# A change to a kernel

A Trainium2 kernel in raw Bass. Each change is traced through the code before it is run; then its result is given, and at the end why.

## The inputs

From the reference program:

~~~python
D_MODEL = 1024
BATCH = 1
SEQ = 512
DEPTH = 2
N_MIXERS = 2
N_A_LAYERS = (DEPTH + 1) // 2
N_B_LAYERS = DEPTH // 2
DIL_CONFIGS = ((128, 1), (512, 4), (2048, 16))
N_GROUPS = len(DIL_CONFIGS)
A_HEADS = 8
A_HEAD_DIM = 128
A_WIDTH = A_HEADS * A_HEAD_DIM
A_QKV_COLS = 3 * N_GROUPS * A_WIDTH
B_HEADS = 8
Q_LORA = 256
KV_LORA = 128
NOPE_DIM = 128
ROPE_DIM = 64
V_DIM = 128
QK_DIM = NOPE_DIM + ROPE_DIM
B_IN_COLS = Q_LORA + KV_LORA + ROPE_DIM
D_FF = 4 * D_MODEL
ROPE_THETA = 10000.0
EPS = 1e-6
Q_BLOCK = 128
NEG_FILL = -1e30
DEPTH_2 = 1
D_MIX = D_MODEL
D_ATTN = D_MIX // 2
D_LRU = D_MIX - D_ATTN
HEAD_DIM = 64
V_DIM_2 = 2 * HEAD_DIM
N_ATTN_HEADS = D_ATTN // V_DIM_2
N_LRU_BLOCKS = 8
LRU_BLOCK = D_LRU // N_LRU_BLOCKS
CONV_WIDTH = 4
CONV_PAD = (CONV_WIDTH // 2, CONV_WIDTH - 1 - CONV_WIDTH // 2)
LRU_C = 8.0
MIX_IN = 3 * D_ATTN + 2 * D_LRU
D_FF_2 = ((8 * D_MODEL // 3 + 127) // 128) * 128
N_SUB = 3
_first_inputs = second_inputs
def setup_inputs(seed=0):
    out = dict(first_inputs(seed))
    for name, value in second_inputs(seed + 1).items():
        if name != "x":
            out[name + "_2"] = value
    return out
def setup_inputs(seed=0):
    import zlib
    import numpy as np
    out = dict(_drawn_inputs(seed))
    spreads = {}
    factors = {'norm_mix': 3.663,
     'a_q_gain': 8.0,
     'a_k_gain': 8.0,
     'b_q_a_gain': 8.0,
     'b_kv_a_gain': 4.324,
     'b_q_gain': 8.0,
     'b_k_gain': 8.0,
     'b_ada_2': 4.08,
     'norm_g_2': 4.033,
     'lru_lambda_2': 25.167,
     'conv_w_2': 5.209,
     'conv_b_2': 8.0,
     'lru_w_gate_2': 5.924,
     'lru_b_gate_2': 8.0}
    for name, (base, spread) in spreads.items():
        noise = np.random.default_rng([zlib.crc32(name.encode()), seed]).standard_normal(out[name].shape)
        drawn = base * np.exp(spread * noise) if base else spread * noise
        out[name] = __import__('jax').numpy.asarray(drawn.astype(out[name].dtype))
    for name, factor in factors.items():
        out[name] = (out[name] * factor).astype(out[name].dtype)
    return out
~~~

## The kernel

This version passes the check below. Parts that the changes do not touch are left out, as marked.

~~~python
from contextlib import ExitStack
import numpy as np
import concourse.bass as bass
from concourse import mybir
F32 = mybir.dt.float32
F32R = mybir.dt.float32r
I32 = mybir.dt.int32
ALU = mybir.AluOpType
ACT = mybir.ActivationFunctionType
AX = mybir.AxisListType
P = 128
T = 512
RES = 4
D = 1024
KT = D // P
# ... lines 16 to 22 left out
FFN_CHUNKS = 4
# ... lines 24 to 31 left out
U_AO = U_A + A_UNITS
U_F0 = U_AO + KT
U_BIN = U_F0 + FFN_CHUNKS * 16
U_BK = U_BIN + 4
U_BV = U_BK + 1
U_BQ = U_BV + 1
U_BO = U_BQ + 3
U_F1 = U_BO + KT
U_S1 = U_F1 + FFN_CHUNKS * 16
U_MI = U_S1 + 2 * 3 * HALF
U_MO = U_MI + 20
U_S2 = U_MO + KT
UNITS = U_S2 + 2 * 3 * HALF
PRE_V = 16
R2 = U_AO
R3 = U_S1
def slot(u):
    if u < R2:
        return u % 3
# ... lines 51 to 56 stand in the diff
def _cols():
    n = 0
    for name, width in (("norm_mix", 16), ("norm_ffn", 16), ("a_q_gain", 3), ("a_k_gain", 3),
                        ("b_q_a_gain", 2), ("b_kv_a_gain", 1), ("b_q_gain", 2), ("b_k_gain", 2),
                        ("b_ada", 72), ("norm_g", 48), ("subln", 1), ("conv_w", 16),
                        ("conv_b", 4), ("gate_b", 16), ("lru_lambda", 8), ("freq", 1), ("eps", 1), ("eps_b", 1),
                        ("one", 1), ("halfpi", 1)):
        COLS[name] = (n, width)
        n += width
    return n
N_COLS = _cols()
def build(nc, stream, x_in, cols_in, crow_in, lam_in, pos_in, ada_in, gate_in, rope_in, consts_in, mask_in, out, stop="all"):
    with ExitStack() as ctx:
# ... lines 70 to 175 left out
        S = {}
        names = ("col_in E_hi E_lo gz mm lo hi raw0 raw1 raw2 raw3 x_in0 x_in1 par_in tab_in msk_in pre_a pre_v pre_p btab gw_in cpos_in out_st "
                 "A_evac A_sq A_sh A_sl A_ms A_ln A_rst A_qn A_rt A_rope A_vt A_V A_S A_pad A_mx A_exp A_p A_T A_pt "
                 "A_PV A_oH A_oL ada0 ada1 ada2 crow_in c_silu AD ADc adp "
                 "BI_ev BI_sq BI_ms BI_ln BI_rst BI_s BI_hi BI_lo B_out B_ea B_ed B_kg B_kq B_kqh B_rot B_t B_rp B_qg B_qs B_ql B_pk "
                 "Q_ms Q_ln Q_rs Q_T Q_rq P_sq P_ms P_ln P_rst P_s P_hi P_lo P_qh B_S B_mx B_nmx B_exp B_pn B_T B_pt B_PV B_oH B_oL "
                 "tb_v tb_x mz M_cv M_hs M_ev M_rot M_c M_qk M_vt M_V M_xc M_g M_sig M_tanh M_exp M_a2 M_m2 M_sqrt M_bx M_h "
                 "M_ge M_th M_gl M_rec M_rh M_rl C_rd C_w C_o")
        for n in names.split():
            S[n] = ctx.enter_context(nc.semaphore(n))
        for n in ("F_r F_s F_hi F_lo F_x Sw_g Sw_s Sw_hi Sw_lo Sw_out Sw_y R_x MO_y N_sq N_ms N_ln N_rst N_s N_hi N_lo "
                  "F_t N_ac Y_ac Y_sq Y_ms Y_ln Y_rst Y_x").split():
            S[n] = ctx.enter_context(nc.semaphore(n))
        CREDIT = {"mm": 3, "lo": 3, "A_mx": 2, "A_T": 2, "A_PV": 1, "A_pt": 2, "A_oL": 1,
                  "AD": 3, "ADc": 1, "F_x": 4, "F_s": 2, "F_lo": 2, "B_oL": 1}
        for n, (m, count) in {"C_S": ("B_S", 32), "C_mx": ("B_mx", 32), "C_nmx": ("B_nmx", 32), "C_exp": ("B_exp", 32),
                              "C_T": ("B_T", 32), "C_pt": ("B_pt", 32), "C_PV": ("B_PV", 32), "C_sq": ("P_sq", 8),
                              "C_ms": ("P_ms", 8), "C_ln": ("P_ln", 8), "C_rst": ("P_rst", 8), "C_s": ("P_s", 16),
                              "C_hi": ("P_hi", 16), "C_lo": ("P_lo", 8)}.items():
            S[n] = S[m]
            CREDIT[n] = count
        def after(name, idx):
            v = idx + 1 + CREDIT.get(name, 0)
            return S[name], (max(v, 0) if isinstance(v, int) else v)
# ... lines 200 to 210 left out
        def b_out(e):
            def ends_unit(f):
                return f in (7, 15, 19, 23, 27)
            if ends_unit(e):
                return after("mm", {7: U_BK, 15: U_BV, 19: U_BQ, 23: U_BQ + 1, 27: U_BQ + 2}[e])
            return after("B_out", sum(not ends_unit(f) for f in range(e)))
        rq = small[:, 8:40]
        def sum_event(nn, last=True):
            return sum(8 if n in (5, 6) else 2 for n in range(nn + last)) - last
# ... lines 220 to 228 left out
        def sw_out(ph, half, o):
            if o == KT - 1:
                return after("mm", (U_S1, U_S2)[ph] + 33 * half + 32)
            return after("Sw_out", (2 * ph + half) * (KT - 1) + o)
        @block.sync
        def _(sp):
# ... lines 235 to 255 left out
            with sp.Fori(1, A_UNITS // 3) as i:
                for j in range(3):
                    load_unit(i * 3 + j, j, 0)
            for u in range(U_AO, U_F0):
                load_unit(u, slot(u), 0)
            def ffn_loads(layer):
                sp.wait_ge(*after(("A_oL", "B_oL")[layer], HEADS - 1))
                sp.dma_start(crow[:], crow_in).then_inc(S["crow_in"], 16)
                if layer == 0:
                    sp.dma_start(b_cos[:], rope_in[2]).then_inc(S["btab"], 16)
                    sp.dma_start(b_sin[:], rope_in[3]).then_inc(S["btab"], 16)
                with sp.Fori(0, FFN_CHUNKS) as i:
                    for j in range(16):
                        load_unit((U_F0, U_F1)[layer] + i * 16 + j, slot((U_F0, U_F1)[layer] + j), 0)
                        if 2 <= j < 2 + ADA_TILES:
                            load_ada((4 * layer + i) * ADA_TILES + j - 2, (j - 2) % 3)
            ffn_loads(0)
            for u in range(U_BIN, U_F1):
                load_unit(u, slot(u), 0)
            ffn_loads(1)
            loop = (UNITS - U_S1) // 3
            with sp.Fori(0, loop) as i:
                for j in range(3):
                    load_unit(U_S1 + i * 3 + j, slot(U_S1 + j), 0)
            for u in range(U_S1 + 3 * loop, UNITS):
                load_unit(u, slot(u), 0)
# ... lines 282 to 313 left out
        def _(pe):
            credits(pe, "mm", "A_T", "A_PV")
# ... lines 316 to 319 left out
            def unit(u, sl, o, xh, xl, ready=None):
                pe.wait_ge(*after("lo", u))
                for k in range(KT):
                    if ready:
                        pe.wait_ge(*ready(k))
                    last = mm3(o, tile_of(w_hi, sl, k), tile_of(w_lo, sl, k), xh[:, k, :], xl[:, k, :], k == 0, k == KT - 1)
                last.then_inc(S["mm"], 1)
            def unit_pair(u, slots, outs, xh, xl, ready):
                pe.wait_ge(*after("lo", u + 1))
                for k in range(KT):
                    pe.wait_ge(*ready(k))
                    for sl, o in zip(slots, outs):
                        last = mm3(o, tile_of(w_hi, sl, k), tile_of(w_lo, sl, k), xh[:, k, :], xl[:, k, :], k == 0, k == KT - 1)
                        if k == KT - 1:
                            last.then_inc(S["mm"], 1)
# ... lines 335 to 347 left out
            def transposes(src, o, n):
                for b in range(n):
                    last = nc.tensor.transpose(o[:, b * P:(b + 1) * P], src[:, b * P:(b + 1) * P], ident[:])
                return last
            def a_post(h, j, par):
                if j == 0:
                    pe.wait_ge(*after("A_V", 3 * h - 1))
                elif j <= 6:
# ... lines 356 to 385 left out
            def a_values(g, r):
# ... lines 387 to 391 left out
                for b in (1, 2):
                    last = nc.tensor.matmul(bank(6, P, r * P), a_v[:, b, r * P:(r + 1) * P], a_pt[:, r, (b + 1) * P:(b + 2) * P],
                                            start=(r == 0 and b == 1), stop=(r == 3 and b == 2), skip_group_check=True)
                if r == 3:
                    out = bank(6).rearrange("p (r i) -> p r i", r=RES)
                    for t in range(4):
                        for c in range(2):
                            u = (t + c) % 4
                            last = nc.tensor.matmul(out[:, :, 32 * t:32 * t + 32], a_v[:, 0, u * P:(u + 1) * P],
                                                    a_pt[:, :, c * P + 32 * t:c * P + 32 * t + 32],
                                                    start=False, stop=(c == 1), skip_group_check=True)
                last.then_inc(S["A_PV"], 1)
# ... lines 404 to 422 left out
            def outward(u0, xh, xl, ready, free, kind, nn):
                pe.wait_ge(*free(1))
                unit_pair(u0, (slot(u0), slot(u0 + 1)), (bank(0), bank(1)), xh, xl, ready)
                for o in range(2, KT):
                    pe.wait_ge(*free(o))
                    unit(u0 + o, slot(u0 + o), bank(o % 4), xh, xl)
                if kind == "Y":
                    collected_sums(kind, nn)
            def ffn(layer, i, first=False, last=False):
                u0 = (U_F0, U_F1)[layer]
                c = 4 * layer + i
                for j in range(16):
                    if first and j in (0, 2):
                        pe.wait_ge(*after("R_x", 8 * layer + 5 + j))
                    if j < 4:
                        pe.wait_ge(*after("F_x", 8 * c + j - 4))
                    elif j < 12:
                        pe.wait_ge(*after("F_s", 8 * c + j - 4))
                    else:
                        pe.wait_ge(*after("F_x", 8 * c + j - 12))
                    sl = slot(u0 + j)
                    if j == 1:
                        unit_pair(u0 + 16 * i, (slot(u0), sl), (bank(0), bank(1)), *FFN_IN[layer], norm_ready(1 + 2 * layer))
                        if first:
                            collected_sums("N", 1 + 2 * layer)
                    elif 2 <= j < 8:
                        unit(u0 + 16 * i + j, sl, bank(j % 4), *FFN_IN[layer])
                    elif j == 9:
                        unit_pair(u0 + 16 * i + 8, (slot(u0 + 8), sl), (bank(0), bank(1)), f_hi, f_lo,
                                  lambda k: after("F_lo", 8 * c + k))
                    elif j >= 10:
                        unit(u0 + 16 * i + j, sl, bank(j % 4), f_hi, f_lo)
                if last and layer == 1:
                    collected_sums("N", 4)
            def swiglu(ph, half):
                u0 = (U_S1, U_S2)[ph] + 33 * half
                c = 2 * ph + half
                for n in range(30):
# ... lines 461 to 463 left out
                    elif e >= 0:
                        pe.wait_ge(*after("Sw_s", HALF * c + e // 2))
                    elif c > 0:
                        pe.wait_ge(*after("Sw_y", 8 * c + e))
                    o = bank(n % 6)
                    if n < 2:
                        if n == 1:
                            unit_pair(u0, (slot(u0), slot(u0 + 1)), (bank(0), bank(1)), h_hi, h_lo, norm_ready((4, 6)[ph]))
                        continue
                    if n < 22:
                        unit(u0 + n, slot(u0 + n), o, h_hi, h_lo)
                        continue
                    d = n - 22
                    for k in range(HALF):
                        w = HALF * d + k
                        u = u0 + 22 + w // KT
# ... lines 480 to 483 left out
                        m = mm3(o, tile_of(w_hi, slot(u), w % KT), tile_of(w_lo, slot(u), w % KT),
                                s_hi[:, k, :], s_lo[:, k, :], k == 0, k == HALF - 1)
                        if w % KT == KT - 1:
                            m.then_inc(S["mm"], 1)
# ... lines 488 to 529 left out
            with pe.Fori(0, 3) as i:
# ... lines 531 to 535 left out
            ffn(0, 0, first=True)
            with pe.Fori(1, FFN_CHUNKS - 1) as i:
                ffn(0, i)
            ffn(0, FFN_CHUNKS - 1, last=True)
            def b_bank_free(e):
                if e < 20:
                    pe.wait_ge(*(after("BI_ev", e) if e < 4 else b_evacuated(e - 4)))
                elif e < 24:
# ... lines 544 to 546 left out
            def b_key_tile(e):
                b_bank_free(e)
                sl = slot(U_BK)
                return mm3(bank(e % 4), tile_of(w_hi, sl, e), tile_of(w_lo, sl, e), b_lh[:, 0, :], b_ll[:, 0, :], True, True)
            def b_value_tile(e):
# ... lines 552 to 554 left out
                whi, wlo = (w[:, slot(U_BV), half * 512:(half + 1) * 512] for w in (w_hi, w_lo))
# ... lines 556 to 559 left out
            def b_query_tile(e):
                b_bank_free(e)
                for k in range(2):
                    u, w = divmod(2 * (e - 16) + k, KT)
                    sl = slot(U_BQ + u)
                    last = mm3(bank(e % 4), tile_of(w_hi, sl, w), tile_of(w_lo, sl, w), b_lh[:, 1 + k, :], b_ll[:, 1 + k, :],
                               k == 0, k == 1)
                return last
# ... lines 568 to 577 left out
            def b_query_sums(g):
# ... lines 579 to 583 left out
                for t in range(4):
                    last = nc.tensor.matmul(o[32 * t:32 * t + 32, :], ones[:, 0:32], b_sqn[:, t, :], start=False, stop=True,
                                            skip_group_check=True)
                last.then_inc(S["Q_ms"], 1)
# ... lines 588 to 593 left out
            unit_pair(U_BIN, (slot(U_BIN), slot(U_BIN + 1)), (bank(0), bank(1)), h_hi, h_lo, norm_ready(2))
            collected_sums("N", 2)
            pe.wait_ge(*after("F_x", 30))
            unit(U_BIN + 2, slot(U_BIN + 2), bank(2), h_hi, h_lo)
# ... lines 598 to 600 left out
            unit(U_BIN + 3, slot(U_BIN + 3), bank(3), h_hi, h_lo)
# ... lines 602 to 617 left out
            for e in range(16, 28):
                if e % 4 == 0:
                    pe.wait_ge(*after("lo", U_BQ + (e - 16) // 4))
# ... lines 621 to 648 left out
            def b_values(m):
# ... lines 650 to 656 left out
                for b in range(RES):
                    last = nc.tensor.matmul(bank(4 + h % 2, P, r * P), b_v[:, b, h * P:(h + 1) * P],
                                            b_pt[:, m % 2, b * P:(b + 1) * P], start=(b == 0), stop=(b == 3))
                last.then_inc(S["B_PV"], 1)
            for m in range(4 * HEADS + 3):
                h, r = divmod(m, 4)
                if m < 4 * HEADS:
                    if r == 0:
                        pe.wait_ge(*after("P_lo", h))
# ... lines 666 to 682 left out
            ffn(1, 0, first=True)
            with pe.Fori(1, FFN_CHUNKS - 1) as i:
                ffn(1, i)
            ffn(1, FFN_CHUNKS - 1, last=True)
# ... lines 687 to 711 left out
            for n in range(20):
                if n == 0:
                    unit_pair(U_MI, (slot(U_MI), slot(U_MI + 1)), (bank(0), bank(1)), h_hi, h_lo, norm_ready(5))
                if n >= 2:
                    pe.wait_ge(*after("M_ev", n - 2))
                    unit(U_MI + n, slot(U_MI + n), bank(n % 2), h_hi, h_lo)
# ... lines 718 to 723 left out
            def c_step(m, scores=True, turn=True, values=True):
                if scores:
# ... lines 726 to 729 left out
                    for s in range(2):
                        half = slice(64 * s, 64 * s + 64)
                        last = nc.tensor.matmul(bank(2 * (m % 2) + s), m_qk[half, hd, r * P:(r + 1) * P], m_qk[half, 4 + hd, :],
                                                start=True, stop=True)
                    last.then_inc(S["C_S"], 1)
# ... lines 735 to 739 left out
                if values:
# ... lines 741 to 746 left out
                    for b in range(RES):
                        last = nc.tensor.matmul(bank(6, P, r * P), m_v[:, hd, b * P:(b + 1) * P],
                                                m_wt[:, (m - 3) % 2, b * P:(b + 1) * P], start=(b == 0), stop=(b == 3))
                    last.then_inc(S["C_PV"], 1)
# ... lines 751 to 762 left out
            outward(U_MO, h_hi, h_lo, mixed, lambda o: after("MO_y", o - 4), "Y", 1)
            x_sums(6)
            swiglu(1, 0)
            swiglu(1, 1)
        @block.scalar
        def _(act):
            A = nc.scalar.activation
            def split(u, u0=None, more=0):
                u0 = u if u0 is None else u0
# ... lines 772 to 778 stand in the diff
                if k >= 2 or nn > 0:
                    act.wait_ge(*after("N_ms", sum_event(nn, False) + k - 2))
                A(sq[:, k % 2, :], src, ACT.Square).then_inc(S["N_sq"], 1)
            def collected_squares(kind, nn, k, src, ready):
                act.wait_ge(*ready)
                if k >= 2:
                    act.wait_ge(*collected(kind, nn, max(k - 2, 1)))
                elif kind == "N" and nn > 0:
                    act.wait_ge(*after("N_ms", sum_event(nn, False) - 1))
                elif nn > 0:
# ... lines 789 to 798 left out
            def norm(nn, free, shift=None):
                act.wait_ge(*after("N_ms", sum_event(nn)))
                inverse_root(bank(7), rst[:, 0, :], D, "N_ln", nn, "N_rst")
                if free is not None:
                    act.wait_ge(*after("mm", free))
# ... lines 804 to 811 left out
            def a_head(h, par, project=True, attend=True, h0=0):
                more = (h - h0) * 3
                for j in range(9):
                    n = 9 * h + j
                    if project:
                        split(U_A + n + 2, U_A + 9 * h0 + j + 2, more)
                        act.wait_ge(*after("mm", U_A + n))
                        if j < 2:
                            act.wait_ge(*after("A_vt", 3 * h - 2 + j))
                        elif j == 6:
# ... lines 822 to 857 left out
            def outward(u0, rx, nn):
                for o in range(KT):
                    split(u0 + o + 2)
# ... lines 861 to 865 left out
            def condition(layer):
                act.wait_ge(S["crow_in"], 16 * (layer + 1))
                A(cexp[:], crow[:], ACT.Exp, scale=-1.0).then_inc(S["c_silu"], 1)
            def ffn(layer, i, first=False, last=False):
                u0 = (U_F0, U_F1)[layer]
                c = 4 * layer + i
                for j in range(16):
                    u = u0 + 16 * i + j
                    if first and j == 2:
                        nn = 1 + 2 * layer
                        act.wait_ge(*after("N_ms", sum_event(nn)))
# ... lines 877 to 883 stand in the diff
                        act.wait_ge(*after("F_s", 8 * c + j - 2))
                        A(f_r[:, j % 2, :], bank(j % 4), ACT.Relu).then_inc(S["F_r"], 1)
                    if 1 <= j < 9:
                        act.wait_ge(*after("F_s", 8 * c + j - 1))
                        if j == 1:
                            act.wait_ge(*after("mm", u0 + 16 * i - 1))
                        A(f_hi[:, j - 1, :], f_s[:, (j - 1) % 2, :], ACT.Copy).then_inc(S["F_hi"], 1)
                    if last and j >= 9:
                        collected_squares("N", 2 + 2 * layer, j - 9, x[:, j - 9, :], after("F_x", 8 * c + j - 9))
                        if layer == 0:
                            gained_high(j - 9, col("norm_mix", 8 + j - 9))
                if last:
                    collected_squares("N", 2 + 2 * layer, 7, x[:, 7, :], after("F_x", 8 * c + 7))
                    if layer == 0:
                        gained_high(7, col("norm_mix", 15))
            def swiglu(ph, half):
                u0 = (U_S1, U_S2)[ph] + 33 * half
                c = 2 * ph + half
                act.preload_act_table_set("silu_and_others")
                for j in range(33):
                    split(u0 + j + 2)
                    if j < 22 and j % 2 == 0:
                        q = HALF * c + j // 2
                        act.wait_ge(*after("mm", u0 + j))
                        act.wait_ge(*after("Sw_s", q - 2))
                        A(s_g[:, q % 2, :], bank(j % 6), ACT.Silu).then_inc(S["Sw_g"], 1)
                    if 2 <= j <= 22 and j % 2 == 0:
                        q = HALF * c + j // 2 - 1
                        act.wait_ge(*after("Sw_s", q))
                        if j == 2 and c > 0:
                            act.wait_ge(*after("mm", u0 - 1))
# ... lines 915 to 946 left out
            def first_evac(j, p, b, free):
                act.wait_ge(*after("mm", U_A + p))
# ... lines 949 to 956 left out
            split(0)
# ... lines 958 to 961 left out
            split(1)
            for k in range(2, KT):
                first_square(k)
            split(2)
            split(3)
            act.wait_ge(*after("N_ms", sum_event(0)))
            inverse_root(bank(7), a_s[:, 0, :], D, "N_ln", 0, "N_rst")
            split(4)
# ... lines 970 to 980 left out
            split(5)
            first_root(0)
            for j in range(2, 6):
                first_evac(j, j + 1, (0, 0, 3, 4, 5, 0)[j], j - 2)
                first_split(j)
                split(j + 4)
                first_root(j - 1)
            split(10)
            first_root(5)
            first_evac(7, 7, 1, 5)
            first_evac(8, 8, 0, 5)
            with act.Fori(0, 3) as i:
                a_head(2 * i + 1, 1, h0=1)
                a_head(2 * i + 2, 0, h0=2)
# ... lines 995 to 1008 stand in the diff
            def b_latent_square(n, src, s, free):
                act.wait_ge(*after("BI_ev", src))
                act.wait_ge(*free)
                A(sq[:, s, :], b_lat[:, src, :], ACT.Square).then_inc(S["BI_sq"], 1)
            def b_latent_high(t):
                act.wait_ge(*after("BI_s", t))
                A(b_lh[:, t, :], nrm[:, t % 2, :], ACT.Copy).then_inc(S["BI_hi"], 1)
            def b_evac(e):
                act.wait_ge(*b_out(e))
                if e < 8:
                    dst = b_kn[:, e, :]
                else:
                    half, tok = divmod(e - 8, 4)
                    dst = b_v[:, tok, half * 512:(half + 1) * 512]
                A(dst, bank(e % 4), ACT.Copy).then_inc(S["B_ea"], 1)
            def b_query_rope(c):
                e = 16 + c
                act.wait_ge(*b_out(e))
                A(b_qr[:, c, :], bank(e % 4), ACT.Copy, scale=col("b_q_gain", 1)).then_inc(S["B_qg"], 1)
                A(b_sqr[:, c, :], bank(e % 4), ACT.Square).then_inc(S["B_qs"], 1)
# ... lines 1029 to 1042 left out
            def b_key_square(h):
                act.wait_ge(*after("B_ea" if h % 2 == 0 else "B_ed", h // 2))
                if h >= 2:
                    act.wait_ge(*after("P_ms", h - 2))
                else:
                    act.wait_ge(*after("BI_ms", 1 + h))
                A(sq[:, h % 2, :], b_kn[:, h, :], ACT.Square).then_inc(S["P_sq"], 1)
# ... lines 1050 to 1054 left out
            def b_key_high(h):
                par = h % 2
                half = slice(64 * par, 64 * par + 64)
                act.wait_ge(*after("P_s", 2 * h))
                if h >= 2:
                    act.wait_ge(*after("B_S", 4 * (h - 2) + 3))
                elif h == 1:
                    act.wait_ge(*after("Q_T", 1))
                A(b_kh[:, par, :], nrm[:, 0, :], ACT.Copy).then_inc(S["P_hi"], 1)
                act.wait_ge(*after("P_s", 2 * h + 1))
# ... lines 1065 to 1074 stand in the diff
            A(b_kr[:], b_lat[:, 1, :], ACT.Copy, scale=col("b_k_gain", 1)).then_inc(S["B_kg"], 1)
            split(U_BK)
            act.wait_ge(*after("BI_ms", 0))
            inverse_root(bank(4), rst[:, 0, :], 128, "BI_ln", 0, "BI_rst")
            b_latent_high(0)
            split(U_BV)
            b_latent_square(1, 2, 0, after("BI_ms", 0))
            b_latent_square(2, 3, 1, after("N_ms", sum_event(2)))
# ... lines 1083 to 1102 stand in the diff
            b_query_nope(1)
            b_key_high(0)
            b_query_nope(2)
            b_query_nope(3)
            b_key_root(1)
            split(U_BO + 1)
            b_query_nope(4)
            b_query_root(0)
            for h in range(5, HEADS):
                b_query_nope(h)
# ... lines 1113 to 1127 left out
            for m in range(4 * HEADS + 2):
# ... lines 1129 to 1132 left out
                    b_exp(m)
                if m == 0:
                    b_query_root(1)
                if r == 0 and 1 <= h and h + 1 < HEADS:
                    b_key_root(h + 1)
                if r == 1 and h + 1 < HEADS:
                    b_key_high(h + 1)
                if r == 2 and h + 2 < HEADS:
                    b_key_square(h + 2)
                if r == 3 and h >= 1:
# ... lines 1143 to 1148 stand in the diff
                ffn(1, i)
            ffn(1, FFN_CHUNKS - 1, last=True)
            def ada_col(sub, kind, k):
                c = 24 * sub + 8 * kind + k
                return ada[:, c:c + 1]
            act.dma_start(c_pos[:], pos_in).then_inc(S["cpos_in"], 16)
            act.wait_ge(*after("adp", 6))
            norm(4, U_S1 - 9, lambda k: ada_col(0, 0, k))
            act.preload_act_table_set("silu_and_others")
            swiglu(0, 0)
# ... lines 1159 to 1164 left out
            def m_evac(n):
                u = U_MI + n
                split(u + 2)
                act.wait_ge(*after("mm", u))
# ... lines 1169 to 1171 left out
                elif n < 8:
# ... lines 1173 to 1248 left out
            act.wait_ge(*after("mm", U_MO - 1))
# ... lines 1250 to 1265 left out
            for o in range(KT):
                split(U_MO + o + 2)
# ... lines 1268 to 1276 left out
        def _(dve):
            V = nc.vector
            credits(dve, "A_mx", "A_oL", "AD", "ADc", "F_x", "F_s", "F_lo", "B_oL")
            def norm(nn, gain, shift=None, src=None):
                def low(k):
                    dve.wait_ge(*after("N_hi", 8 * nn + k))
                    if shift is None:
                        V.tensor_tensor(h_lo[:, k, :], nrm[:, k % 2, :], f32(h_hi[:, k, :]), ALU.subtract).then_inc(S["N_lo"], 1)
                    else:
                        V.scalar_tensor_tensor(out=h_lo[:, k, :], in0=nrm[:, k % 2, :], scalar=shift(k), in1=f32(h_hi[:, k, :]),
                                               op0=ALU.add, op1=ALU.subtract).then_inc(S["N_lo"], 1)
                dve.wait_ge(*after("N_rst", nn))
                for k in range(KT):
# ... lines 1290 to 1293 left out
                    if k >= 1:
                        low(k - 1)
                low(7)
# ... lines 1297 to 1305 left out
            def low(u, sl):
                dve.wait_ge(*after("hi", u))
                V.tensor_tensor(w_lo[:, sl, :], raw[:, sl, :], f32(w_hi[:, sl, :]), ALU.subtract).then_inc(S["lo"], 1)
# ... lines 1309 to 1318 left out
            def first_scaled(p, out, src, r):
                dve.wait_ge(*after("mm", U_A + p))
# ... lines 1321 to 1334 left out
            low(0, 0)
# ... lines 1336 to 1338 left out
            low(1, 1)
            for k in range(2, 7):
                collect("N", 0, k)
            low(2, 2)
            low(3, 0)
# ... lines 1344 to 1347 left out
            dve.wait_ge(*after("N_rst", 0))
# ... lines 1349 to 1353 left out
            low(4, 1)
# ... lines 1355 to 1361 left out
            def a_rope(h, j, par):
# ... lines 1363 to 1373 left out
                if not isinstance(h, int) or h >= 2:
# ... lines 1375 to 1384 left out
            def a_value(h, j):
                dve.wait_ge(*after("A_vt", 3 * h + j - 6))
                if not isinstance(h, int) or h >= 1:
                    dve.wait_ge(*after("A_PV", 4 * h - 1))
                V.tensor_copy(a_v[:, j - 6, :], bank(7)).then_inc(S["A_V"], 1)
            def a_head(h, par, project=True, attend=True):
                g = h - 1
                for j in range(9):
# ... lines 1393 to 1408 left out
                    if project:
                        low(9 * h + j + 2, (j + 2) % 3)
# ... lines 1411 to 1426 left out
            low(5, 2)
# ... lines 1428 to 1430 left out
            for j in range(2, 6):
                a_square_low(0, j)
                low(j + 4, (j + 4) % 3)
                a_rope(0, j - 1, 0)
            low(10, 1)
# ... lines 1436 to 1438 left out
            with dve.Fori(0, 3) as i:
# ... lines 1440 to 1443 left out
            def outward(u0, nn):
                for o in range(KT):
                    low(u0 + o + 2, slot(u0 + o + 2))
# ... lines 1447 to 1449 left out
                        gained_low(nn, o - 1, col("norm_ffn", 4 * (nn - 1) + o - 1), FFN_IN[nn // 2])
                    dve.wait_ge(*after("mm", u0 + o))
                    V.tensor_tensor(x[:, o, :], x[:, o, :], bank(o % 4), ALU.add).then_inc(S["R_x"], 1)
                gained_low(nn, 7, col("norm_ffn", 4 * (nn - 1) + 7), FFN_IN[nn // 2])
            def condition(layer):
                dve.wait_ge(*after("c_silu", 4 * layer))
                V.tensor_scalar(cexp[:], cexp[:], 1.0, None, ALU.add).then_inc(S["c_silu"], 1)
                dve.wait_ge(*after("c_silu", 4 * layer + 1))
                V.reciprocal(cexp[:], cexp[:]).then_inc(S["c_silu"], 1)
# ... lines 1459 to 1470 stand in the diff
                        V.tensor_tensor(f_s[:, j % 2, :], f_r[:, j % 2, :], bank(j % 4), ALU.mult).then_inc(S["F_s"], 1)
                    if 1 <= j < 9:
                        dve.wait_ge(*after("F_hi", 8 * c + j - 1))
                        V.tensor_tensor(f_lo[:, j - 1, :], f_s[:, (j - 1) % 2, :], f32(f_hi[:, j - 1, :]), ALU.subtract) \
                         .then_inc(S["F_lo"], 1)
                    if j < ADA_TILES:
                        dve.wait_ge(S[f"ada{j % 3}"], 16 * (3 * c + j // 3 + 1))
                        if j == 0:
                            dve.wait_ge(*after("ADc", c - 1))
                        V.tensor_tensor_reduce(out=ada_raw[:, j % 3, :], in0=ada_raw[:, j % 3, :], in1=crow[:], scale=1.0, scalar=0.0,
                                               op0=ALU.mult, op1=ALU.add, accum_out=small[:, j:j + 1]).then_inc(S["AD"], 1)
                    if j == 10:
                        dve.wait_ge(*after("AD", ADA_TILES * c + ADA_TILES - 1))
                        V.tensor_copy(ada[:, bass.ds(ADA_TILES * c, ADA_TILES)], small[:, 0:ADA_TILES]).then_inc(S["ADc"], 1)
                    if last and j >= 10:
                        collect("N", 2 + 2 * layer, j - 9)
                    if last and j >= 9 and layer == 0:
                        gained_low(2, j - 9, col("norm_mix", 8 + j - 9))
                    if j >= 8:
                        dve.wait_ge(*after("mm", u))
                        o = j - 8
                        down = bank(j % 4)
                        if j == 8:
                            dve.wait_ge(*after("N_rst", 1 + 2 * layer))
                        dve.wait_ge(*after("F_x", 8 * c + o - 1))
                        V.tensor_tensor(nrm[:, 1, :], down, rst[:, 1, :], ALU.mult).then_inc(S["F_t"], 1)
                        dve.wait_ge(*after("F_t", 8 * c + o))
                        V.tensor_tensor(x[:, o, :], x[:, o, :], nrm[:, 1, :], ALU.add).then_inc(S["F_x"], 1)
# ... lines 1499 to 1509 stand in the diff
            link(V.reciprocal(w_, w_))
            dve.wait_ge(*after("pre_a", 3))
            link(V.tensor_tensor(w_, w_, small[:, 16:24], ALU.mult))
            link(V.tensor_tensor(w_, w_, z_, ALU.add))
            link(V.tensor_tensor(w_, w_, e_, ALU.mult))
            link(V.tensor_scalar(z_, lam, -1.0, 0.0, ALU.mult, ALU.max))
            link(V.tensor_tensor(u_, w_, z_, ALU.add))
            link(V.tensor_scalar(w_, u_, 8.0, None, ALU.mult))
            link(V.tensor_scalar(z_, u_, -8.0, None, ALU.mult))
            dve.wait_ge(*after("pre_a", 0))
            link(V.tensor_tensor(small[:, 57:58], small[:, 15:16], small[:, 14:15], ALU.subtract))
# ... lines 1521 to 1530 stand in the diff
            def b_latent_scaled(t):
                dve.wait_ge(*after("BI_rst", min(t, 1)))
                gain, src = (col("b_kv_a_gain"), 0) if t == 0 else (col("b_q_a_gain", t - 1), t + 1)
                V.scalar_tensor_tensor(out=nrm[:, t % 2, :], in0=b_lat[:, src, :], scalar=gain, in1=rst[:, min(t, 1), :],
                                       op0=ALU.mult, op1=ALU.mult).then_inc(S["BI_s"], 1)
            def b_latent_low(t):
                dve.wait_ge(*after("BI_hi", t))
                V.tensor_tensor(b_ll[:, t, :], nrm[:, t % 2, :], f32(b_lh[:, t, :]), ALU.subtract).then_inc(S["BI_lo"], 1)
            def b_evac(e):
                dve.wait_ge(*b_out(e))
                if e < 8:
                    dst = b_kn[:, e, :]
                else:
                    half, tok = divmod(e - 8, 4)
                    dst = b_v[:, tok, half * 512:(half + 1) * 512]
                V.tensor_copy(dst, bank(e % 4)).then_inc(S["B_ed"], 1)
            def b_rope(n):
                dst = b_qr[:, n - 1, :] if n else b_kr[:]
                dve.wait_ge(*after("B_rot", n))
                dve.wait_ge(*(after("B_rp", n - 1) if n else after("B_kq", 0)))
                V.tensor_tensor(b_tmp[:], bank(7), b_sin[:], ALU.mult).then_inc(S["B_t"], 1)
                V.tensor_tensor(dst, dst, b_cos[:], ALU.mult).then_inc(S["B_t"], 1)
                dve.wait_ge(*after("B_t", 2 * n + 1))
                V.tensor_tensor(dst, dst, b_tmp[:], ALU.add).then_inc(S["B_rp"], 1)
            def b_query_low(h):
                dve.wait_ge(*after("B_qs", 4 + h))
                V.tensor_tensor(h_lo[:, h, :], bank((20 + h) % 4), f32(h_hi[:, h, :]), ALU.subtract).then_inc(S["B_ql"], 1)
            def b_query_scale(g):
                dve.wait_ge(*after("Q_T", g))
                V.tensor_copy(rq[:, 16 * g:16 * g + 16].rearrange("p (t r) -> p t r", r=RES),
# ... lines 1561 to 1568 stand in the diff
            def b_key_low(h):
                par = h % 2
                half, other = (slice(64 * p, 64 * p + 64) for p in (par, 1 - par))
                if h >= 2:
                    dve.wait_ge(*after("B_S", 4 * (h - 2) + 3))
                dve.wait_ge(*after("P_hi", 2 * h))
                V.tensor_tensor(b_kl[:, par, :], nrm[:, 0, :], f32(b_kh[:, par, :]), ALU.subtract)
                dve.wait_ge(*after("P_hi", 2 * h + 1))
                V.tensor_tensor(b_krl[:, par, :], nrm[:, 1, :], f32(b_krh[:, par, :]), ALU.subtract)
                dve.wait_ge(*after("P_qh", h))
# ... lines 1579 to 1587 stand in the diff
            V.tensor_tensor(b_krq[64:128, :], b_tmp[64:128, :], f32(b_krq[64:128, :]), ALU.subtract).then_inc(S["B_kq"], 1)
            low(U_BK, slot(U_BK))
            b_latent_scaled(0)
            b_latent_low(0)
            b_latent(2)
            low(U_BV, slot(U_BV))
            V.tensor_tensor(small[:, 60:61], col("b_q_gain", 0), col("b_k_gain", 0), ALU.mult)
            V.memset(pick[0:64, 0:32], 1.0)
            V.memset(pick[0:64, 32:64], 0.0)
            V.memset(pick[64:128, 0:32], 0.0)
            V.memset(pick[64:128, 32:64], 1.0).then_inc(S["B_pk"], 1)
            b_latent(3)
            for e in range(1, 8, 2):
                b_evac(e)
            low(U_BQ, slot(U_BQ))
# ... lines 1603 to 1614 stand in the diff
                b_rope(1 + c)
            b_query_low(0)
            b_query_low(1)
            b_rope(4)
            b_key_low(0)
            low(U_BO, slot(U_BO))
            for h in range(2, 5):
                b_query_low(h)
            b_key_scaled(1)
            low(U_BO + 1, slot(U_BO + 1))
# ... lines 1625 to 1648 left out
                if m:
                    b_probs(m - 1)
                if m == 1:
                    b_query_scale(1)
                if r == 1 and 1 <= h and h + 1 < HEADS:
                    b_key_scaled(h + 1)
                if r == 2 and h + 1 < HEADS:
                    b_key_low(h + 1)
                if r == 3 and h >= 1:
                    b_output(h - 1)
# ... lines 1659 to 1668 stand in the diff
            def gains(n):
                c = COLS["norm_g"][0] + 8 * n
                return cols[:, c:c + 8]
            dve.wait_ge(*after("ADc", 7))
            V.tensor_tensor(ada[:], ada[:], cols[:, COLS["b_ada"][0]:COLS["b_ada"][0] + 72], ALU.add).then_inc(S["adp"], 1)
            dve.wait_ge(*after("adp", 0))
            for sub in range(3):
                V.scalar_tensor_tensor(out=ada_cols(sub, 1), in0=ada_cols(sub, 1), scalar=1.0, in1=gains(2 * sub),
                                       op0=ALU.add, op1=ALU.mult).then_inc(S["adp"], 1)
                V.scalar_tensor_tensor(out=ada_cols(sub, 2), in0=ada_cols(sub, 2), scalar=(0.5, 1.0, 0.5)[sub],
# ... lines 1679 to 1705 left out
            def swiglu(ph, half):
                c = 2 * ph + half
                u0 = (U_S1, U_S2)[ph] + 33 * half
# ... lines 1709 to 1711 left out
                ready = u0 + 2
                def lows(end):
                    nonlocal ready
                    while ready < min(end, UNITS):
                        low(ready, slot(ready))
                        ready += 1
                for jj in range(HALF):
                    q = HALF * c + jj
                    lows(u0 + 2 * jj + 3)
# ... lines 1721 to 1725 left out
                    dve.wait_ge(*after("mm", u0 + 2 * jj + 1))
# ... lines 1727 to 1731 left out
                    lows(u0 + 2 * jj + 4)
                product_low(HALF * c + HALF - 1, HALF - 1)
                for d in range(KT):
                    lows(min(u0 + 25 + (HALF * d + HALF - 1) // KT, u0 + 35))
# ... lines 1736 to 1803 left out
            for n in range(20):
                low(U_MI + n + 2, slot(U_MI + n + 2))
# ... lines 1806 to 1867 left out
            for o in range(KT):
                low(U_MO + o + 2, slot(U_MO + o + 2))
                if o >= 2:
                    collect("Y", 1, o - 1)
                dve.wait_ge(*after("mm", U_MO + o))
# ... lines 1873 to 1922 left out
def kernel(**inputs):
# ... lines 1924 to 1932 left out
    def ffn_units(w1, w2):
        up, down = units_by_column(w1), tiles(w2)
        for c in range(FFN_CHUNKS):
# ... lines 1936 to 2002 left out
~~~

## The check

Each version is built for the chip and then run in the instruction-level simulator with its race detector on. The run must end, and the outputs must be finite and agree with the reference within bounds. A version can fail by a data race, a semaphore race, a deadlock, NaN or inf, wrong values, a read of memory that it has not written, or a refusal by the build. The simulator fills memory that was never written with NaN and refuses most reads of bytes that still belong to an earlier tile. The race detector takes semaphore waits and drains, with what follows from them, as order. Queue order serves between TensorE's matmuls and transposes, except in the row-tile case below; on another engine it does not order a compute instruction's write after an earlier compute instruction's read, whatever the distance. It also counts as data races, when nothing orders them, two engines on one PSUM bank and 32-partition quadrant, reads included; two matmuls from different row tiles of one tiling mode into one bank and quadrant; and two Pool instructions in which different Q7 cores both read or both write the same 16 partitions, the cores being counted from each operand's start partition. A wait on an engine's compute instruction covers its earlier compute instructions. Most reads of SBUF or PSUM bytes last written under another tensor's name are refused, padding included.

## Change 1, to the kernel above

~~~diff
--- before.py
+++ after.py
@@ -51,6 +51,8 @@
     if u < R3:
         return (u - R2) % 4
     return ((R3 - R2) % 4 + (u - R3) % 3) % 4
+def slot_before(u):
+    return max((v for v in range(u) if slot(v) == slot(u)), default=u - 4)
 def slot_use(u):
     return sum(slot(v) == slot(u) for v in range(u))
 COLS = {}
@@ -772,7 +774,7 @@
                 if u0 >= UNITS:
                     return
                 act.wait_ge(S[f"raw{slot(u0)}"], 16 * (slot_use(u0) + more + 1))
-                act.wait_ge(*after("mm", u - 3))
+                act.wait_ge(*after("mm", slot_before(u) if isinstance(u, int) else u - 3))
                 A(w_hi[:, slot(u0), :], raw[:, slot(u0), :], ACT.Copy).then_inc(S["hi"], 1)
             def squares(nn, k, src, ready):
                 act.wait_ge(*ready)
@@ -877,7 +879,7 @@
                         inverse_root(bank(7), rst[:, 1, :], D, "N_ln", nn, "N_rst", -1.0)
                     if last:
                         split(u + 2)
-                    else:
+                    elif not (first and j < 2):
                         split(u + 2, u0 + j + 2, 4 * i)
                     if j < 8:
                         act.wait_ge(*after("mm", u))
@@ -995,14 +997,16 @@
             a_head(7, 1, h0=7)
             a_head(8, 0, project=False)
             outward(U_AO, ("R_x", 0), 1)
+            split(U_F0 + 2)
+            split(U_F0 + 3)
             condition(0)
             lam = COLS["lru_lambda"][0]
             A(small[:, 16:24], cols[:, lam:lam + 8], ACT.Abs).then_inc(S["pre_a"], 1)
             act.wait_ge(*after("pre_a", 1))
             A(small[:, 24:32], small[:, 16:24], ACT.Exp, scale=-1.0).then_inc(S["pre_a"], 1)
+            ffn(0, 0, first=True)
             act.wait_ge(*after("pre_v", 1))
             A(small[:, 16:24], small[:, 32:40], ACT.Ln).then_inc(S["pre_a"], 1)
-            ffn(0, 0, first=True)
             with act.Fori(1, FFN_CHUNKS - 1) as i:
                 ffn(0, i)
             ffn(0, FFN_CHUNKS - 1, last=True)
@@ -1065,10 +1069,10 @@
                 A(b_krh[:, par, :], nrm[:, 1, :], ACT.Copy).then_inc(S["P_hi"], 1)
                 act.wait_ge(*after("B_rp", 1 + h // 2))
                 A(b_qs[half, par, :], b_qr[half, h // 2, :], ACT.Copy).then_inc(S["P_qh"], 1)
+            split(U_BIN + 2)
+            split(U_BIN + 3)
             act.wait_ge(*after("N_ms", sum_event(2)))
             inverse_root(bank(7), rst[:, 1, :], D, "N_ln", 2, "N_rst")
-            split(U_BIN + 2)
-            split(U_BIN + 3)
             b_latent_square(0, 0, 0, after("N_ms", sum_event(2)))
             act.wait_ge(*after("BI_ev", 1))
             A(b_krq[:], b_lat[:, 1, :], ACT.Square).then_inc(S["B_kqh"], 1)
@@ -1083,20 +1087,20 @@
             split(U_BQ)
             for e in range(0, 8, 2):
                 b_evac(e)
+            b_key_square(0)
             act.wait_ge(*after("BI_ms", 2))
             inverse_root(bank(5), rst[:, 1, :], 256, "BI_ln", 1, "BI_rst")
-            b_key_square(0)
-            split(U_BQ + 1)
+            b_evac(8)
             b_latent_high(1)
             b_latent_high(2)
-            for e in range(8, 16, 2):
-                b_evac(e)
+            b_evac(10)
+            b_evac(12)
+            split(U_BQ + 1)
+            b_evac(14)
             split(U_BQ + 2)
             b_key_square(1)
-            for c in range(2):
-                b_query_rope(c)
             b_key_root(0)
-            for c in range(2, 4):
+            for c in range(4):
                 b_query_rope(c)
             split(U_BO)
             b_query_nope(0)
@@ -1143,6 +1147,8 @@
                     b_output(h - 1)
             b_output(7)
             outward(U_BO, ("R_x", 8), 3)
+            split(U_F1 + 2)
+            split(U_F1 + 3)
             condition(1)
             ffn(1, 0, first=True)
             with act.Fori(1, FFN_CHUNKS - 1) as i:
@@ -1459,12 +1465,13 @@
                 dve.wait_ge(*after("c_silu", 4 * layer + 2))
                 V.tensor_tensor(crow[:], crow[:], cexp[:], ALU.mult).then_inc(S["c_silu"], 1)
                 dve.wait_ge(*after("c_silu", 4 * layer + 3))
-            def ffn(layer, i, last=False):
+            def ffn(layer, i, first=False, last=False):
                 u0 = (U_F0, U_F1)[layer]
                 c = 4 * layer + i
                 for j in range(16):
                     u = u0 + 16 * i + j
-                    low(u + 2, slot(u + 2) if last else slot(u0 + j + 2))
+                    if not (first and j < 2):
+                        low(u + 2, slot(u + 2) if last else slot(u0 + j + 2))
                     if j < 8:
                         dve.wait_ge(*after("F_r", 8 * c + j))
                         dve.wait_ge(*after("F_lo", 8 * c + j - 2))
@@ -1499,11 +1506,16 @@
                 if last and layer == 0:
                     gained_low(2, 7, col("norm_mix", 15))
             outward(U_AO, 1)
+            low(U_F0 + 2, slot(U_F0 + 2))
+            low(U_F0 + 3, slot(U_F0 + 3))
             condition(0)
             e_, u_, w_, z_ = small[:, 24:32], small[:, 32:40], small[:, 40:48], small[:, 48:56]
             lam = cols[:, COLS["lru_lambda"][0]:COLS["lru_lambda"][0] + 8]
             dve.wait_ge(*after("pre_a", 2))
             link(V.tensor_scalar(u_, e_, 1.0, None, ALU.add))
+            ffn(0, 0, first=True)
+            with dve.Fori(1, FFN_CHUNKS - 1) as i:
+                ffn(0, i)
             link(V.tensor_scalar(w_, u_, -1.0, None, ALU.add))
             link(V.tensor_scalar(z_, w_, 0.0, None, ALU.is_equal))
             link(V.tensor_tensor(w_, w_, z_, ALU.add))
@@ -1521,10 +1533,7 @@
             link(V.tensor_scalar(small[:, 56:57], small[:, 57:58], -LAMBDA_INIT, None, ALU.add))
             link(V.tensor_scalar(small[:, 58:59], col("subln"), 1.0 - LAMBDA_INIT, None, ALU.mult))
             assert pre[0] == PRE_V
-            with dve.Fori(0, FFN_CHUNKS - 1) as i:
-                ffn(0, i)
-            ffn(0, FFN_CHUNKS - 1, True)
-            dve.wait_ge(*after("N_rst", 2))
+            ffn(0, FFN_CHUNKS - 1, last=True)
             def b_latent(o):
                 dve.wait_ge(*after("mm", U_BIN + o))
                 V.tensor_tensor(b_lat[:, o, :], bank(o), rst[:, 1, :], ALU.mult).then_inc(S["BI_ev"], 1)
@@ -1561,8 +1570,7 @@
                               bank(7).rearrange("p (r t d) -> p t r d", r=RES, t=4)[:, :, :, 0]).then_inc(S["Q_rq"], 1)
             def b_key_scaled(h):
                 dve.wait_ge(*after("P_rst", h))
-                if h:
-                    dve.wait_ge(*after("P_lo", h - 1))
+                dve.wait_ge(*(after("P_lo", h - 1) if h else after("B_rp", 0)))
                 V.scalar_tensor_tensor(out=nrm[:, 0, :], in0=b_kn[:, h, :], scalar=small[:, 60:61], in1=rst[:, h % 2, :],
                                        op0=ALU.mult, op1=ALU.mult).then_inc(S["P_s"], 1)
                 V.tensor_tensor(nrm[:, 1, :], b_kr[:], rst[:, h % 2, :], ALU.mult).then_inc(S["P_s"], 1)
@@ -1579,9 +1587,10 @@
                 V.tensor_tensor(b_qs[other, par, :], b_qr[half, h // 2, :], f32(b_qs[half, par, :]), ALU.subtract) \
                  .then_inc(S["P_lo"], 1)
             low(U_BIN + 2, slot(U_BIN + 2))
+            low(U_BIN + 3, slot(U_BIN + 3))
+            dve.wait_ge(*after("N_rst", 2))
             b_latent(0)
             b_latent(1)
-            low(U_BIN + 3, slot(U_BIN + 3))
             dve.wait_ge(*after("B_kqh", 0))
             V.tensor_tensor(b_tmp[64:128, :], b_lat[64:128, 1, :], b_lat[64:128, 1, :], ALU.mult).then_inc(S["B_kqh"], 1)
             dve.wait_ge(*after("B_kqh", 1))
@@ -1603,12 +1612,14 @@
             dve.wait_ge(S["btab"], 32)
             b_latent_scaled(1)
             b_latent_scaled(2)
+            b_evac(9)
+            b_evac(11)
             b_latent_low(1)
             b_latent_low(2)
+            b_evac(13)
+            b_evac(15)
             b_rope(0)
             low(U_BQ + 1, slot(U_BQ + 1))
-            for e in range(9, 16, 2):
-                b_evac(e)
             low(U_BQ + 2, slot(U_BQ + 2))
             b_key_scaled(0)
             for c in range(3):
@@ -1659,10 +1670,13 @@
             b_probs(4 * HEADS - 1)
             b_output(7)
             outward(U_BO, 3)
+            low(U_F1 + 2, slot(U_F1 + 2))
+            low(U_F1 + 3, slot(U_F1 + 3))
             condition(1)
-            with dve.Fori(0, FFN_CHUNKS - 1) as i:
+            ffn(1, 0, first=True)
+            with dve.Fori(1, FFN_CHUNKS - 1) as i:
                 ffn(1, i)
-            ffn(1, FFN_CHUNKS - 1, True)
+            ffn(1, FFN_CHUNKS - 1, last=True)
             def ada_cols(sub, kind):
                 c = 24 * sub + 8 * kind
                 return ada[:, c:c + 8]
~~~

### Trace

1. Hunks in diff order.
   - `slot_before` is new: the last earlier unit in the same slot, default `u - 4`.
   - `split` waits on `mm` of that unit when `u` is an int (touches `w_hi`, `hi`).
   - Scalar `ffn` skips the split at j < 2 when `first`.
   - Scalar main adds splits of U_F0+2 and +3, and moves the Ln of `small[:, 16:24]` after `ffn(0, 0)`.
   - Splits of U_BIN+2 and +3 go before `inverse_root(bank(7), ...)`.
   - The scalar B projections are reordered (banks 0-3, bank 5, `sq`, `rst`, `b_lh`).
   - Splits of U_F1+2 and +3 are added.
   - Vector `ffn` gains `first`, with two lows moved out. The `link` chain on `small[:, 40:56]` moves behind three chunks.
   - The `N_rst` 2 wait moves after two lows.
   - `b_key_scaled(0)` gains a `B_rp` wait.
   - Vector evacuations 9-15 move around the latents and `b_rope(0)`.
   - Layer 1 gets the same `ffn` treatment.

2. Unit numbers. 8 heads of 9 units give 72, so U_AO=72 (with U_A=0), U_F0=80, U_BIN=144, U_BK=148, U_BV=149, U_BQ=150, U_BO=153, U_F1=161, U_S1=225. Slots are u%3 below 72, (u-72)%4 below 225, then 1 + (u-225)%3.
   - `slot_before`: u=3 gives 0, 72 gives 69, 73 gives 70, 74 gives 71, 75 gives default 71, 76 gives 72, 148 gives 144, 225 gives 221, 226 gives 222, 227 gives 223, 228 gives 225.
   - First units: u=0 waits for -4+1+3=0, u=1 for 1, u=2 for 2, all within the `mm` credit of 3.
   - Symbolic `u` keeps u-3, which is stricter than u-4 in the four-slot region.

3. Is the new wait enough for `w_hi` and `w_lo`? PE's `mm` for unit v comes after its last tile read, and PE waited `lo` of v, so `mm(v)` also covers the vector read of `w_hi` in `low(v)`. `low(u)` waits `hi` u, which inherits the scalar wait. For B units, `mm` 148 comes with e=7, 149 with e=15, and 150 with e=19. Each is the last reader of its slot. The slot contents are safe.

4. Did something lean on the stricter wait?
   - `f_hi` is overwritten at j=1 behind its own `after("mm", u0 + 16 * i - 1)`, and `f_lo` follows through `F_hi`.
   - Relu waits `mm` u. `norm(4, ...)` waits `N_ms` of sum 4, issued after unit 224.
   - Unit 75 is the weakest case: slot 3 has no earlier unit, and the wait falls from `mm` 72 to `mm` 71, which PE reaches before head 7's attention. If slot 3 of `w_hi` shared bytes with an attention buffer, this would matter. The allocations are left out. By name the slot is one tensor, and no printed line makes a conflict.

5. Are the `hi` and `lo` counts still in unit order? Scalar `outward(U_AO)` ends with split(81). Then come 82 and 83, `ffn` j=0,1 skip, and j=2 splits 84. Vector is identical: low 81, 82, 83, then 84. The last chunk ends at 145, then both do 146, 147, 148. Layer 1: `outward` ends at 162, then 163, 164, and j=2 takes 165. Scalar `ffn(1, 0, first=True)` already passes the flag, and vector now passes it too. Counts match.

6. Can splits 82 and 83 block before `condition(0)`? They wait `mm` 78 and 79, from `outward`, and the raw loads. The loads are in `ffn_loads` after `A_oL` of head 7. Only one ada tile stands before the load of 83, in the first of three slots. Vector lows 82 and 83 wait only these splits. `crow` is loaded before them. No cycle; PE at j=2 finds `lo` 82 ready.

7. The `small` chain.
   - Exp is `pre_a` event 2. Vector waits it, then writes `u_` as `pre_v` event 1 before `ffn(0, 0)`. Scalar waits `pre_v` 1 after its own `ffn(0, 0)`, already met.
   - Vector waits `pre_a` 3 after chunks 0 to 2. Scalar issued Ln before its chunk 1, so that is reachable.
   - Between, `ffn` writes `small[:, 0:9]` and reads `0:9`. The chain lives in 16:56.
   - `u_` is overwritten only after the `pre_a` 3 wait, which covers Ln's read. The 15 printed links plus one earlier agree with PRE_V = 16. None sits in a Fori, so no wait value repeats.
   - Vector chunks are 0, then 1 and 2, then 3: all four run once. With int c=0, `after("ADc", -1)` is value 1, the credit.

8. BIN region. Splits 146 and 147 wait `mm` 142 and 143, the last two down units of chunk 3, which need only `F_x` and `lo`. The scalar engine then waits `N_ms` 2. PE's pair 144/145 needs `lo` 145 and the gained halves, already issued. Vector does low 146 and 147, then waits `N_rst` 2, and only after that does `b_latent(0)` read `rst[:, 1, :]`. Ordered, no cycle.

9. Scalar B order: evac 0,2,4,6, `b_key_square(0)`, BI root, evac 8, highs 1,2, evac 10,12, split 151, evac 14, split 152, `b_key_square(1)`, `b_key_root(0)`, ropes 0-3. Vector: evac 1..7, scaled 1,2, evac 9,11, lows 1,2, evac 13,15, `b_rope(0)`.
   - `b_key_square(0)` waits `B_ea` 0 and `BI_ms` 1, so `sq` slot 0 is free.
   - e=8 needs evac 4 and `lo` 149. e=12 needs evac 8. e=13 needs evac 9, after scaled 2, which needs the BI root, issued before evac 8. e=14 needs evac 10; e=15 needs evac 11. Lows 1,2 need highs 1,2, issued after evac 8. The chain advances.
   - `B_ea` and `B_ed` keep their event order, so indices hold.

10. `b_rope(0)` now follows evacuations 13 and 15. Would PE need `B_rp` 0 before e=13? The PE lines there are left out; the printed tile functions wait only on banks. Likewise `b_key_root(0)` now precedes ropes 0 and 1. It would deadlock if PE put the sum for `P_ms` 0 behind e=20, which needs bank 0 freed by rope 0. For their banks, tiles 16 to 19 need only evacuations 12 to 15. PE's place for that sum is left out, and nothing printed shows a cycle.

11. `b_key_scaled(0)` writes both `nrm` halves and reads `b_kr`. Does anything order it after `b_latent_low(1)`, `b_latent_low(2)` and the rope's write? The queue alone would not: for `nrm`, the check does not take queue order to put a write after an earlier compute instruction's read on this engine, and for `b_kr` the Trainium skill (VectorE, the DRAIN section) says the drain does not make a same-engine read after write safe. The new `after("B_rp", 0)` wait is on an instruction later than both lows, so it covers them. The scalar reads of `nrm` are covered by the `BI_hi` waits. `rst[:, 0, :]` was last read by `b_latent_scaled(0)`, which scalar awaited through `BI_s` 0. `rst[:, 1, :]` is rewritten after `BI_ms` 2, whose inputs are the finished latents.

12. PSUM: each moved evacuation keeps its `b_out` wait and its bank, e % 4. PE refills the banks of evacuations 8 to 15 only after `b_evacuated`. Scalar on bank 0 beside vector on bank 1 are different banks, which the Trainium skill (PSUM page) allows at once.

13. Weighing. No printed line shows a fault. The riskiest new access is `b_key_scaled(0)` over `nrm` and `b_kr`, closed by `after("B_rp", 0)`. What remains is the hidden PE order around `P_ms` 0 and `B_rot` 0, a possible deadlock, and unit 75's weaker wait. The forecast is that the version should pass.

Verdict before the run: it passes the check (chance of passing: 78 in 100).

### Result

The version passed the check. It also gave the right result on a Trainium2 chip.

## Why change 1 passed

A near version failed with a data race:

~~~text
RaceCondition: Single-core race (core 0)
READ(b_kr_90) without proper synchronization with prior op WRITE(b_kr_90) which is DVE instruction #954, but this READ is only synchronized with DVE instructions through #953.
Prior Instruction I-15996 : DVE TensorTensor wait:S[B_t]>=2 out=[dt.float32@b_kr_90_set:[[512, 128], [1, 512]]] in=[dt.float32@b_kr_90_set:[[512, 128], [1, 512]], dt.float32@b_tmp_97_set:[[512, 128], [1, 512]]] op=AluOpType.add  update:S[B_rp]++1
[cut]
~~~

From that version to this one:

~~~diff
--- before.py
+++ after.py
@@ -1571,6 +1571,5 @@
             def b_key_scaled(h):
                 dve.wait_ge(*after("P_rst", h))
-                if h:
-                    dve.wait_ge(*after("P_lo", h - 1))
+                dve.wait_ge(*(after("P_lo", h - 1) if h else after("B_rp", 0)))
                 V.scalar_tensor_tensor(out=nrm[:, 0, :], in0=b_kn[:, h, :], scalar=small[:, 60:61], in1=rst[:, h % 2, :],
                                        op0=ALU.mult, op1=ALU.mult).then_inc(S["P_s"], 1)
~~~

The easiest place to break was the read of `b_kr` in `b_key_scaled(0)`. `b_rope(0)` writes `b_kr` with the add that increments `B_rp`, and `V.tensor_tensor(nrm[:, 1, :], b_kr[:], rst[:, h % 2, :], ALU.mult)` reads it later on the same engine. The Trainium skill (VectorE, the DRAIN section) says the drain does not make a same-engine read after write safe.

In the original kernel `if h:` gave head 0 no direct wait. A detour likely served. `b_evac(13)` stood after `b_rope(0)`, PE needed it to free bank 1 for e=17, and the scalar engine issued `b_key_root(0)` only after `b_query_rope(1)`, which waits for e=17. So `P_rst` 0 followed the add. The bodies of `b_evacuated` and `b_key_root` are left out.

`b_evac(9)` and `b_evac(11)` also stood after the rope, and PE needed the first to free bank 1 for e=13. The change moves all four odd evacuations from 9 to 15 before the rope, and `b_key_root(0)` before the query ropes, which cuts these paths. `after("B_rp", 0)` replaces it.

The near version lacked only that wait. Its message names `b_kr_90` and an add with `wait:S[B_t]>=2` and `S[B_rp]++1`, which is the add of `b_rope(0)`, with the read synchronized only through #953, one instruction short of #954. The printed part of the message does not name the reader. The only line that differs is the wait for head 0 in `b_key_scaled`, and the multiply behind it reads `b_kr`, so it is the multiply in `b_key_scaled(0)`.

The trace in hindsight. The forecast was right. Step 11 decided it: it asked what orders the `b_kr` read and the `nrm` writes and closed both with `after("B_rp", 0)`. It did not say which path had protected head 0 before.

One statement in step 7 is false: the chain does not live in `small[:, 16:56]` alone. Its last links write `small[:, 56:59]`, and one reads columns 14 and 15. These columns also lie outside the `0:9` that `ffn` uses, so the conclusion of the step stands. Step 10 says that for their banks tiles 16 to 19 need only evacuations 12 to 15; the printed loop also makes e=16 wait for `lo` of U_BQ, which the vector engine produces earlier.

Recounted: U_BIN=144, U_S1=225, `slot_before` of 225 is 221, and 15 printed links. Step 10 rested on left-out PE lines, step 4 on left-out allocations, and step 7's sixteenth link is unseen. The pass settles the possible deadlock around `P_ms` 0 and `B_rot` 0 and the weaker wait of unit 75 for the simulator; the chip result was right too.

To carry over. When a change moves bank evacuations or another engine's root ahead of a rope, check whether a same-engine read after write was ordered only by the detour through those instructions, and whether a direct semaphore wait now stands before the read.
